# A change to a kernel

A Trainium2 kernel in raw Bass. Each change is traced through the code before it is run; then its result is given, and at the end why.

## The inputs

From the reference program:

~~~python
D_MODEL = 1024
BATCH = 1
SEQ = 128
DEPTH = 1
DEC_BATCH = 1
DEC_SEQ = 512
PAST_LEN = 128
GRID_W = 64
Q_BLOCK = 128
RMS_EPS = 1e-6
ROPE_THETA = 10000.0
N_MOD = 6
H_A = 8
KV_A = 2
HD_A = 128
H_B = 8
Q_LORA = 256
KV_LORA = 128
NOPE_B = 128
ROPE_B = 64
VD_B = 128
N_EXPERTS = 64
TOP_K = 8
N_GROUPS = 8
TOPK_GROUPS = 4
D_EXPERT = 256
D_SHARED = 256
ROUTED_SCALE = 2.5
EXPERT_BLOCK = 128
IN_SIZES = (H_A * HD_A, KV_A * HD_A, KV_A * HD_A, Q_LORA, KV_LORA, ROPE_B, D_MODEL, D_MODEL)
D_IN = H_A * HD_A + 2 * KV_A * HD_A + Q_LORA + KV_LORA + ROPE_B + 2 * D_MODEL
kernel_name = 'hybrid_gqa_mla_moe_diffusion_step'
~~~

The reference program's inputs, by name, type and shape:

~~~text
x_prompt: float32 [1, 128, 1024]
x_sample: float32 [1, 512, 1024]
c: float32 [1, 1024]
cache_gqa_k: float32 [1, 1, 2, 128, 128]
cache_gqa_v: float32 [1, 1, 2, 128, 128]
cache_mla_ckv: float32 [1, 1, 128, 128]
cache_mla_krope: float32 [1, 1, 128, 64]
c_ctx: float32 [1024]
w_mod: float32 [1, 1024, 6144]
b_mod: float32 [1, 6144]
norm1_g: float32 [1, 1024]
norm2_g: float32 [1, 1024]
w_in: float32 [1, 1024, 4032]
gqa_qn: float32 [1, 128]
gqa_kn: float32 [1, 128]
mla_qa_g: float32 [1, 256]
mla_kva_g: float32 [1, 128]
w_qb: float32 [1, 256, 1536]
w_kvb: float32 [1, 128, 2048]
mla_qn_nope: float32 [1, 128]
mla_qn_rope: float32 [1, 64]
mla_kn_nope: float32 [1, 128]
mla_kn_rope: float32 [1, 64]
w_oa: float32 [1, 1024, 1024]
w_ob: float32 [1, 1024, 1024]
w_out: float32 [1, 1024, 1024]
w_router: float32 [1, 1024, 64]
router_bias: float32 [1, 64]
w_e1: float32 [1, 64, 1024, 256]
w_e3: float32 [1, 64, 1024, 256]
w_e2: float32 [1, 64, 256, 1024]
w_s1: float32 [1, 1024, 256]
w_s3: float32 [1, 1024, 256]
w_s2: float32 [1, 256, 1024]
~~~

## The kernel

This version passes the check below. Parts that the changes do not touch are left out, as marked.

~~~python
from contextlib import ExitStack
import numpy as np
# ... lines 3 to 8 stand in the diff
AX_X = mybir.AxisListType.X
P = 128
D = 1024
SEQ, LAT, PAST = 128, 512, 128
TOK = SEQ + LAT
NT = TOK // P
KT = D // P
GRID_W = 64
EPS = 1e-6
THETA = 10000.0
N_MOD = 6
HA, KVA, HD = 8, 2, 128
HB, QL, KVL, NOPE, ROPE, VD = 8, 256, 128, 128, 64, 128
KEYS = TOK + PAST
NK = KEYS // P
NE, TOPK, NG, TOPG = 64, 8, 8, 4
FE = 256
ROUTED_SCALE = 2.5
BIG = 1e30
OVF = TOK * TOPK // P
NBLK = NE + OVF
RING = 4
C_QA, C_KA, C_VA = 0, 1024, 1280
C_CQ, C_CKV, C_KR = 1536, 1792, 1920
C_GA, C_GB = 1984, 3008
ZN = C_GA - C_KA
Z_K, Z_V, Z_CQ, Z_CKV, Z_KR = 0, 256, 512, 768, 896
# ... lines 36 to 46 stand in the diff
            v = v.rearrange("p (a b c) -> p a b c", a=shape[0], b=shape[1])
        return v
def program(nc, I, O, S):
    ctx = ExitStack()
    with ctx:
        build(nc, I, O, S, ctx)
def build(nc, I, O, S, ctx):
    def sb(name, shape, dt=F32):
        return ctx.enter_context(nc.sbuf_tensor(name, shape, dt))
    def sem(name):
# ... lines 57 to 63 stand in the diff
    ident = sb("ident", [P, P])
    cols = sb("cols", [P, 84])
    modc = sb("modc", [P, 16, 2])
    small = sb("small", [P, 128])
    nhalf = sb("nhalf", [P, 16])
    psum = ctx.enter_context(nc.psum_tensor("psum", [P, 4096], F32))
    def bank(b, n=1):
        return psum[:, b * 512:(b + n) * 512]
    CqA = mem.at(M_TB, NT, HD)
    SqA = mem.at(M_TB + 640, NT, HD)
    CkA = mem.at(M_TB + 1280, NT, HD)
    SkA = mem.at(M_TB + 1920, NT, HD)
    CqB = mem.at(M_TB + 2560, NT, ROPE)
    SqB = mem.at(M_TB + 2880, NT, ROPE)
    CkB = mem.at(M_TB + 3200, NT, ROPE)
    SkB = mem.at(M_TB + 3520, NT, ROPE)
    kTA = mem.at(M_TB + 3840, KVA, KEYS)
    vA = mem.at(M_TB + 5376, NK, KVA, HD)
    krT = mem.at(M_TB + 6912, KEYS, rows=ROPE)
    cqT = mem.at(M_TB + 7680, 2, TOK)
    ckvT = mem.at(M_TB + 8960, KEYS)
# ... lines 85 to 111 left out
    rows = mem.at(M_SC + 5120, 128, rows=84)
    xt = mem.at(M_SC, NT, D)
    sqd = mem.at(M_SC + 5248, D)
    gA = mem.at(M_R + 6144 + 7680, 4, HD)
    gB = mem.at(M_R + 6144 + 7680 + 512, 4, ROPE)
    wmod = [mem.at(M_OA + 4096 * b, KT, 512) for b in range(4)]
    wz = mem.at(M_R + 6144, KT, ZN)
    w_mod_v = I["w_mod"][0].rearrange("(k p) n -> p k n", p=P)
    w_in_v = I["w_in"][0].rearrange("(k p) n -> p k n", p=P)
    pm = bank(7)[:, 0:32].rearrange("p (c y) -> p c y", y=2)
    modr = mem.at(M_SC + 6272, 4, 512, rows=2)
    class Chain:
        def __init__(self, eng, s, n=0):
            self.eng, self.s, self.n = eng, s, n
        def __call__(self, ins):
            self.n = self.n + 1
            ins.then_inc(self.s, 1)
            self.eng.wait_ge(self.s, self.n)
    with nc.Block() as block:
        @block.sync
        def _(sp):
            sp.dma_start(rows[0:8, :], I["c_ctx"].rearrange("(k p) -> k p", p=P)).then_inc(s_rows, 16)
            sp.dma_start(rows[8:16, :], I["c"].rearrange("a (k p) -> (a k) p", p=P)).then_inc(s_rows, 16)
            sp.dma_start(rows[16:64, :], I["b_mod"].rearrange("a (k p) -> (a k) p", p=P)).then_inc(s_rows, 16)
            sp.dma_start(rows[64:72, :], I["norm1_g"].rearrange("a (k p) -> (a k) p", p=P)).then_inc(s_rows, 16)
            sp.dma_start(rows[72:80, :], I["norm2_g"].rearrange("a (k p) -> (a k) p", p=P)).then_inc(s_rows, 16)
            sp.dma_start(rows[80:82, :], I["mla_qa_g"].rearrange("a (k p) -> (a k) p", p=P)).then_inc(s_rows, 16)
            sp.dma_start(rows[82:83, :], I["mla_qn_nope"]).then_inc(s_rows, 16)
            sp.dma_start(rows[83:84, :], I["mla_kn_nope"]).then_inc(s_rows, 16)
# ... lines 141 to 149 left out
            for n, (dst, src, w) in enumerate((
# ... lines 151 to 153 left out
                sp.dma_start(dst[:, 0, :], src.to_broadcast([P, w])).then_inc(s_gain, 16)
                sp.dma_start(dst[:, 1, 0:h], src[:, h:w].to_broadcast([P, h])).then_inc(s_gain, 16)
                sp.dma_start(dst[:, 1, h:w], src[:, 0:h].to_broadcast([P, h])).then_inc(s_gain, 16)
            for dst, src in ((CqA, I["cos_a"]), (SqA, I["sin_a"]), (CqB, I["cos_b"]), (SqB, I["sin_b"])):
                sp.dma_start(dst, src.rearrange("(t p) w -> p t w", p=P)).then_inc(s_tabs, 16)
            sp.dma_start(wz, w_in_v[:, :, C_KA:C_GA]).then_inc(s_wz, 16)
        @block.gpsimd
        def _(pool):
            pool.memset(nhalf[:, :], -0.5).then_inc(s_p, 1)
            pool.memset(invlen[:, 0:2], 1.0 / HD).then_inc(s_p, 1)
            pool.memset(invlen[:, 2:3], 1.0 / QL).then_inc(s_p, 1)
            pool.memset(invlen[:, 3:4], 1.0 / KVL).then_inc(s_p, 1)
            pool.memset(invlen[:, 4:5], 1.0 / ROPE).then_inc(s_p, 1)
            pool.wait_ge(s_sqx, NT)
            pool.wait_ge(s_p, 5)
            pool.tensor_scalar(ss, ss, 1.0 / D, EPS, ALU.mult, ALU.add).then_inc(s_p, 1)
            pool.wait_ge(s_p, 6)
            pool.tensor_tensor(rstd, ss, nhalf[:, 0:NT], ALU.pow).then_inc(s_rstd, 1)
        @block.scalar
        def _(act):
            act.wait_ge(s_rows, 16 * 8)
            act.activation(rows[0:16, :], rows[0:16, :], ACT.Silu).then_inc(s_silu, 1)
            for t in range(NT):
                act.wait_ge(s_x[t], 16)
                if t:
                    act.wait_ge(s_sqx, t)
                act.activation(sqd, xt[:, t, :], ACT.Square, accum_out=ss[:, t:t + 1]).then_inc(s_sqx, 1)
            for c in range(4):
                act.wait_ge(s_mod1, c + 1)
                act.activation(modr[:, c, :], bank(c)[0:2, :], ACT.Copy).then_inc(s_modr, 1)
            act.wait_ge(s_A1, 3)
            for t in range(NT):
                y = min(t, 1)
                act.wait_ge(s_xT, t + 1)
                for k in range(4, 8):
                    ins = act.activation(hT[:, k, t * P:(t + 1) * P],
                                         bank(2 * (t % 2) + 1)[:, (k - 4) * P:(k - 3) * P], ACT.Identity,
                                         bias=modc[:, k, y:y + 1], scale=A1[:, k, y:y + 1])
                ins.then_inc(s_xeA, 1)
        @block.vector
        def _(dve):
# ... lines 195 to 212 left out
            for t in range(NT):
                y = min(t, 1)
                dve.wait_ge(s_xT, t + 1)
                for k in range(4):
                    ins = dve.tensor_scalar(hT[:, k, t * P:(t + 1) * P],
                                            bank(2 * (t % 2))[:, k * P:(k + 1) * P],
                                            A1[:, k, y:y + 1], modc[:, k, y:y + 1], ALU.mult, ALU.add)
                ins.then_inc(s_xeV, 1)
        @block.tensor
        def _(pe):
            pe.wait_ge(s_const, 16)
            pe.wait_ge(s_silu, 1)
            pe.transpose(bank(6)[:, 0:84], rows[0:84, :], ident[0:84, 0:84]).then_inc(s_rowsT, 1)
            pe.wait_ge(s_cols, 1)
            for c in range(4):
                for k in range(KT):
                    if k % (KT // 2) == 0:
                        pe.wait_ge(s_wm[2 * c + min(k, 1)], 16)
                    mm = pe.matmul(bank(c)[0:2, :], cols[:, k:k + 9:8], wmod[c][:, k, :],
                                   start=(k == 0), stop=(k == KT - 1))
                mm.then_inc(s_mod1, 1)
# ... lines 234 to 243 left out
                for k in range(KT):
                    tr = pe.transpose(bank(2 * (t % 2), 2)[:, k * P:(k + 1) * P],
                                      xt[:, t, k * P:(k + 1) * P], ident[:, :])
                tr.then_inc(s_xT, 1)
    zs = [mem.at(M_SC + 960 * b, ZN) for b in range(2)]
    zq = [mem.at(M_SC + 1920 + 960 * b, ZN) for b in range(2)]
    zn = [mem.at(M_SC + 3840 + 960 * b, ZN) for b in range(2)]
    rot = mem.at(M_SC + 5760, 256)
    kgB = mem.at(M_SC + 6016, KVL)
# ... lines 253 to 258 stand in the diff
    s_z = sem("s_z")
    s_zs = sem("s_zs")
    s_zq = sem("s_zq")
    s_zm = sem("s_zm")
    s_zr = sem("s_zr")
    s_zn = sem("s_zn")
    s_zT = sem("s_zT")
    s_zeV, s_zeA = sem("s_zeV"), sem("s_zeA")
    s_cache = sem("s_cache")
# ... lines 268 to 273 left out
    def project_gqa(pe, h, t):
        for k in range(KT):
            mm = pe.matmul(pZ[:, t * P:(t + 1) * P], hT[:, k, t * P:(t + 1) * P],
                           wq[:, k, bass.ds(h * HD, HD)], start=(k == 0), stop=(k == KT - 1))
        return mm
    def project_mla(pe, h, t):
        w = NOPE + ROPE
        for k in range(2):
            pe.matmul(pZ[:, t * P:(t + 1) * P], cqT[:, k, t * P:(t + 1) * P],
                      wqb[:, k, bass.ds(h * w, NOPE)], start=(k == 0), stop=(k == 1))
        for k in range(2):
            mm = pe.matmul(pZ[:, 640 + t * ROPE:640 + (t + 1) * ROPE], cqT[:, k, t * P:(t + 1) * P],
                           wqb[:, k, bass.ds(h * w + NOPE, ROPE)], start=(k == 0), stop=(k == 1))
        return mm
    with nc.Block() as block:
        @block.sync
        def _(sp):
            for g in range(KVA):
                sp.dma_start(cache[:, g * HD:(g + 1) * HD], I["cache_gqa_k"][0, 0, g]).then_inc(s_cache, 16)
                sp.dma_start(vA[:, 1, g, :], I["cache_gqa_v"][0, 0, g]).then_inc(s_vc, 16)
            sp.dma_start(cache[:, 256:384], I["cache_mla_ckv"][0, 0]).then_inc(s_cache, 16)
            sp.dma_start(cache[:, 384:448], I["cache_mla_krope"][0, 0]).then_inc(s_cache, 16)
            sp.dma_start(kgB, I["mla_kva_g"].to_broadcast([P, KVL])).then_inc(s_cache, 16)
            sp.dma_start(wq, w_in_v[:, :, C_QA:C_KA]).then_inc(s_wq, 16)
            sp.dma_start(wkvb, I["w_kvb"][0]).then_inc(s_wkvb, 16)
            sp.wait_ge(s_zn, 1)
            for g in range(KVA):
                sp.dma_start(O["gk"][0, 0, g], zn[0][:, Z_K + g * HD:Z_K + (g + 1) * HD]).then_inc(s_out, 16)
                sp.dma_start(O["gv"][0, 0, g], vA[:, 0, g, :]).then_inc(s_out, 16)
            sp.dma_start(O["ckv"][0, 0], zn[0][:, Z_CKV:Z_CKV + KVL]).then_inc(s_out, 16)
            sp.dma_start(O["kr"][0, 0], zn[0][:, Z_KR:Z_KR + ROPE]).then_inc(s_out, 16)
            sp.wait_ge(s_out, 16 * 6)
        @block.tensor
        def _(pe):
            pe.wait_ge(s_wz, 16)
            def project(t):
# ... lines 310 to 312 left out
                for c0, c1, bb in ((0, 512, b), (512, ZN, b + 1)):
                    for k in range(KT):
                        mm = pe.matmul(bank(bb)[:, 0:c1 - c0], hT[:, k, t * P:(t + 1) * P], wz[:, k, c0:c1],
                                       start=(k == 0), stop=(k == KT - 1))
                mm.then_inc(s_z, 1)
            def turn(t):
                if t < NT:
                    pe.wait_ge(s_zn, t + 1)
                    src = [zn[t % 2][:, o:o + w] for o, w in ((0, P), (P, P), (Z_CQ, P), (Z_CQ + P, P),
                                                              (Z_CKV, P), (Z_KR, ROPE))]
                    at = [0, 1, 2, 3, 4, 5]
                else:
                    pe.wait_ge(s_cache, 16 * 5)
                    src = [cache[:, o:o + w] for o, w in ((0, P), (P, P), (256, P), (384, ROPE))]
# ... lines 327 to 330 left out
                for a, s in zip(at, src):
# ... lines 332 to 345 left out
        def _(act):
            def take(t):
# ... lines 348 to 350 left out
                act.activation(zs[t % 2], psum[:, 1024 * (t % 2):1024 * (t % 2) + ZN], ACT.Copy).then_inc(s_zs, 1)
                act.wait_ge(s_zs, t + 1)
                act.activation(vA[:, key_col(t) // P, :, :].rearrange("p g d -> p (g d)"),
                               zs[t % 2][:, Z_V:Z_V + 256], ACT.Copy)
                act.activation(zq[t % 2], zs[t % 2], ACT.Square).then_inc(s_zq, 1)
            def untangle(t):
                act.wait_ge(s_zT, t + 1)
                c = key_col(t) if t < NT else P
                act.activation(ckvT[:, c:c + P], bank(5)[:, 0:P], ACT.Copy)
                act.activation(krT[:, c:c + P], bank(5)[0:ROPE, P:2 * P], ACT.Copy).then_inc(s_zeA, 1)
# ... lines 361 to 368 left out
        def _(pool):
            for t in range(NT):
                pool.wait_ge(s_zm, t + 1)
                pool.tensor_scalar(ss, ss, EPS, None, ALU.add).then_inc(s_p2, 1)
                pool.wait_ge(s_p2, t + 1)
                pool.tensor_tensor(rstd, ss, nhalf[:, 0:5], ALU.pow).then_inc(s_zr, 1)
        @block.vector
        def _(dve):
# ... lines 377 to 381 left out
            for q, k, raw, g, w, scale in ((CqA, CkA, CqA, gA, HD, SCALE_A), (SqA, SkA, SqA, gA, HD, SCALE_A),
                                           (CqB, CkB, CqB, gB, ROPE, SCALE_B), (SqB, SkB, SqB, gB, ROPE, SCALE_B)):
                swapped = int(raw is SqA or raw is SqB)
                chain(dve.tensor_tensor(k, raw, over(g[:, 2 + swapped, :], w), ALU.mult))
                chain(dve.tensor_tensor(q, raw, over(g[:, swapped, :], w), ALU.mult))
# ... lines 387 to 424 left out
            def untangle(t):
                dve.wait_ge(s_zT, t + 1)
                c = key_col(t) if t < NT else P
                ins = dve.tensor_copy(kTA[:, :, c:c + P], bank(4)[:, 0:256].rearrange("p (g d) -> p g d", g=KVA))
                if t < NT:
                    for j in range(2):
                        ins = dve.tensor_scalar(cqT[:, j, t * P:(t + 1) * P], bank(4)[:, (2 + j) * P:(3 + j) * P],
                                                cols[:, 80 + j:81 + j], None, ALU.mult)
                ins.then_inc(s_zeV, 1)
# ... lines 434 to 443 left out
    qTh = mem.at(M_SC + 2560, TOK)
    qrT = mem.at(M_SC + 3200, TOK, rows=ROPE)
# ... lines 446 to 450 left out
    rsum = small[:, 56:61]
    rinv = small[:, 64:69]
    hss = small[:, 72:82]
    hrs = small[:, 88:98]
    MODS = 4
    wmh = mem.at(M_OB + KT * HA * HD, KT, 512)
    modrow = mem.at(M_R + 11264, MODS * D, rows=2)
    gainrow = mem.at(M_R + 11264 + MODS * D, D, rows=2)
    pM = bank(7)[0:2, :]
# ... lines 460 to 467 stand in the diff
    def attend(kind, oT, kT_of, v_of):
        mla = kind == "b"
        names = ("S", "nm", "exp", "ri", "pn", "T", "TeV", "TeA", "Z", "sq", "ss", "ms", "rs", "qn", "rot", "q",
                 "QT", "qe", "O", "Oe", "C", "Ce", "vh", "qr") + (() if mla else ("wm", "br", "M", "Me", "mr"))
        s = {n: nc.alloc_semaphore(name=f"s_{kind}_{n}") for n in names}
        nh = HA
        NS = 2 if mla else 1
        with nc.Block() as block:
# ... lines 476 to 483 stand in the diff
                    sp.dma_start(modrow, I["b_mod"][:, 2 * D:6 * D].to_broadcast([2, MODS * D])).then_inc(s["br"], 16)
                    sp.dma_start(gainrow, I["norm2_g"].to_broadcast([2, D])).then_inc(s["br"], 16)
                    sp.dma_start(wmh, w_mod_v[:, :, 2 * D:2 * D + 512]).then_inc(s["wm"], 16)
                    with sp.Fori(1, nh) as h:
                        sp.wait_ge(s["M"], h)
                        sp.dma_start(wmh, w_mod_v[:, :, bass.ds(h * 512 + 2 * D, 512)]).then_inc(s["wm"], 16)
                    sp.wait_ge(s["mr"], 1)
                    sp.dma_start(S["mod_rows"].rearrange("(v y) d -> y v d", y=2),
                                 modrow.rearrange("y (v d) -> y v d", v=MODS)).then_inc(s_mrow, 16)
                    sp.wait_ge(s_mrow, 16)
            @block.tensor
            def _(pe):
                def project(h, t):
                    mm = (project_mla if mla else project_gqa)(pe, h, t)
                    if t == NT - 1:
                        mm.then_inc(s["Z"], 1)
# ... lines 500 to 511 left out
                def scores(h, t):
# ... lines 513 to 519 left out
                    parts = [(0, 0, P)] if t == 0 else [(0, 2 * P, LAT), (LAT, P, P)]
                    for o, c, w in parts:
                        mm = pe.matmul(pS[:, o:o + w], q, kT(c, w), start=True, stop=not mla)
                        if mla:
                            mm = pe.matmul(pS[:, o:o + w], r, krT[:, c:c + w], start=False, stop=True)
                    mm.then_inc(s["S"], 1)
# ... lines 526 to 534 left out
                def values(h, t):
# ... lines 536 to 545 left out
                    for j, kt in enumerate(KEY_TILES):
                        mm = pe.matmul(pO[:, (t - 1) * P:t * P], vh[:, kt, :], pT[:, j, (t - 1) * P:t * P],
                                       start=(j == 0), stop=(j == 4))
                    if t == NT - 1:
                        mm.then_inc(s["O"], 1)
                def modulation(h, part):
                    if part == 0:
                        pe.wait_ge(s["wm"], 16 * (h + 1))
                        pe.wait_ge(s["Ce"], h + 1)
                    for k in range(4 * part, 4 * part + 4):
                        mm = pe.matmul(pM, cols[:, k:k + 9:8], wmh[:, k, :], start=(k == 0), stop=(k == KT - 1))
                    if part == 1:
                        mm.then_inc(s["M"], 1)
# ... lines 559 to 581 left out
                with pe.Fori(0, nh - 1) as h:
# ... lines 583 to 585 left out
            def _(act):
# ... lines 587 to 590 left out
                def take_q(h):
                    act.wait_ge(s["QT"], h + 1)
                    if mla:
                        act.activation(qTh, pZ[:, 0:TOK], ACT.Copy, scale=qk_gain).then_inc(s["qe"], 1)
                    else:
                        act.activation(qTh, pZ[:, 0:TOK], ACT.Copy).then_inc(s["qe"], 1)
                def take_r(h):
                    act.wait_ge(s["qr"], h + 1)
                    act.activation(qrT, pZ[0:ROPE, 0:TOK], ACT.Copy).then_inc(s["qe"], 1)
                def take_p(h, t):
                    act.wait_ge(s["T"], NT * h + t + 1)
                    act.activation(pT[:, 4, (t - 1) * P:t * P], pT_ps[:, 512:640], ACT.Copy).then_inc(s["TeA"], 1)
                def head(h, more):
                    for t in range(NT):
                        w = P if t == 0 else 640
                        if t == 3:
                            act.wait_ge(s["C"], h + 1)
                            act.activation(oT[:, bass.ds(h, 1), 0:P].rearrange("p a t -> p (a t)"), pC, ACT.Copy)\
# ... lines 609 to 624 left out
                    act.activation(oT[:, bass.ds(h, 1), P:TOK].rearrange("p a t -> p (a t)"), pO,
                                   ACT.Copy).then_inc(s["Oe"], 1)
# ... lines 627 to 631 left out
                with act.Fori(0, nh - 1) as h:
# ... lines 633 to 635 left out
            def _(pool):
                ns = NT * NS
                def prep(h):
                    pool.wait_ge(s["ms"], h + 1)
                    pool.tensor_tensor(hrs[:, 0:ns], hss[:, 0:ns], nhalf[:, 0:ns], ALU.pow).then_inc(s["rs"], 1)
                def copy_v(h):
                    pool.tensor_copy(vh, v_of(h)).then_inc(s["vh"], 1)
                prep(0)
                copy_v(0)
                with pool.Fori(0, nh - 1) as h:
                    prep(h + 1)
                    pool.wait_ge(s["O"], h + 1)
                    copy_v(h + 1)
            @block.vector
            def _(dve):
# ... lines 651 to 657 left out
                def sums(h):
                    dve.wait_ge(s["sq"], h + 1)
                    a = hz[:, 0:640].rearrange("p (t d) -> p t d", t=NT)
                    ins = dve.tensor_reduce(hss[:, 0:NT], a, AX_X, ALU.add)
                    if mla:
                        b = hz[:, 640:960].rearrange("p (t d) -> p t d", t=NT)
                        ins.then_inc(s["ss"], 1)
# ... lines 665 to 670 left out
                    else:
                        ins.then_inc(s["ss"], 1)
# ... lines 673 to 683 left out
                def rotate(h, part):
                    if part == 0:
# ... lines 686 to 711 left out
                def take_mod(h):
                    dve.wait_ge(s["M"], h + 1)
                    row = modrow[:, bass.ds(h * 512, 512)]
# ... lines 715 to 738 left out
                with dve.Fori(0, nh - 1) as h:
# ... lines 740 to 746 left out
        nc.clear_and_free_semaphores(list(s.values()))
        nc.all_engine_barrier()
    def kT_gqa(h):
        return lambda c, w: kTA[:, h // (HA // KVA), c:c + w] if isinstance(h, int) else \
            kTA[:, bass.ds(h // (HA // KVA), 1), c:c + w].rearrange("p a k -> p (a k)")
    def v_gqa(h):
        if isinstance(h, int):
            return vA[:, :, h // (HA // KVA), :]
        return vA[:, :, bass.ds(h // (HA // KVA), 1), :].rearrange("p k a d -> p k (a d)")
    attend("a", oA, kT_gqa, v_gqa)
    kB = mem.at(M_R, HB, KEYS)
    vB = mem.at(M_R + 6144, NK, HB, VD)
# ... lines 759 to 764 left out
    KV = NOPE + VD
    pKV = [psum[:, 1536 * b:1536 * (b + 1)].rearrange("p (k c) -> p k c", c=KV) for b in range(2)]
    pKT = psum[:, 3072:3072 + KEYS]
    with nc.Block() as block:
        @block.sync
        def _(sp):
            sp.dma_start(wqb, I["w_qb"][0].rearrange("(k p) n -> p k n", p=P)).then_inc(s_wqb, 16)
        @block.tensor
        def _(pe):
            pe.wait_ge(s_wkvb, 16)
            def expand(h, b, first=False):
                if not first:
                    pe.wait_ge(sk["v"], h)
                for kt in range(NK):
                    mm = pe.matmul(pKV[b][:, kt, :], ckvT[:, kt * P:(kt + 1) * P], wkvb[:, bass.ds(h * KV, KV)],
                                   start=True, stop=True)
                mm.then_inc(sk["kv"], 1)
# ... lines 782 to 788 left out
            with pe.Fori(0, HB // 2 - 1) as i:
# ... lines 790 to 800 left out
        def _(act):
            def squares(h, b):
                act.wait_ge(sk["kv"], h + 1)
                act.activation(kz[b].rearrange("p (k d) -> p k d", k=NK), pKV[b][:, :, 0:NOPE], ACT.Square)\
                   .then_inc(sk["sq"], 1)
            def take_v(h, b):
                act.wait_ge(sk["kn"], h + 1)
                act.activation(vB[:, :, bass.ds(h, 1), :].rearrange("p k a d -> p k (a d)"), pKV[b][:, :, NOPE:KV],
                               ACT.Copy).then_inc(sk["v"], 1)
            act.sem_inc(sk["v"], 1)
            squares(0, 0)
            with act.Fori(0, HB // 2 - 1) as i:
                for b in range(2):
                    squares(2 * i + b + 1, 1 - b)
                    take_v(2 * i + b, b)
            squares(HB - 1, 1)
            take_v(HB - 2, 0)
            take_v(HB - 1, 1)
        @block.gpsimd
        def _(pool):
            with pool.Fori(0, HB // 2) as i:
                for b in range(2):
                    pool.wait_ge(sk["ms"], 2 * i + b + 1)
                    pool.tensor_tensor(krs[b], kss[b], nhalf[:, 0:NK], ALU.pow).then_inc(sk["rs"], 1)
        @block.vector
        def _(dve):
# ... lines 827 to 836 left out
            def take(h):
                dve.wait_ge(sk["T"], h + 1)
                dve.tensor_copy(kB[:, bass.ds(h, 1), :].rearrange("p a k -> p (a k)"), pKT).then_inc(sk["e"], 1)
# ... lines 840 to 843 left out
            with dve.Fori(0, HB // 2 - 1) as i:
                for b in (1, 0):
                    h = 2 * i + 2 - b
                    norm(h, b)
                    take(h - 1)
                    sums(h + 1, 1 - b)
            norm(HB - 1, 1)
            take(HB - 2)
            take(HB - 1)
# ... lines 853 to 928 stand in the diff
    xres = [mem.at(M_TB + 5120 + 1024 * b, D) for b in range(2)]
    h2 = mem.at(M_TB + 7168, D)
    h2p = mem.at(M_TB + 8192, D)
    wr = mem.at(M_OB + 3072, KT, NE)
    rbias = mem.at(M_SC + 8392, NE)
    sc = mem.at(M_OB + 3584, NT, NE)
    RS1, RS2 = small[:, 0:1], small[:, 1:2]
    sel = mem.at(M_OB + 3904, NT, NE)
    wn = mem.at(M_OB + 4224, NT, NE)
    rsc = mem.at(M_OB + 4544, 576)
# ... lines 939 to 941 left out
    cst = sb("cst", [P, 128 + 128 + 64 + 64 + 1 + 64 + 64])
# ... lines 943 to 947 left out
    tabs = mem.at(M_TB + 9288, NBLK + RING, 4).bitcast(I32)
    w13 = [mem.at(M_R + 6144 * ((u + 1) % RING), 2, KT, FE) for u in range(RING)]
    w2 = [mem.at(M_R + 6144 * ((u + 1) % RING) + 4096, 2, D) for u in range(RING)]
    SH = RING - 1
# ... lines 952 to 966 left out
    def select(dve, t):
# ... lines 968 to 970 left out
        for g in range(NG):
            ins = dve.max(gm8[:, g, :], bia[:, g * 8:g * 8 + 8])
        chain(ins)
# ... lines 974 to 997 left out
    with nc.Block() as block:
        @block.sync
        def _(sp):
            sp.wait_ge(s_mrow, 16)
            sp.dma_start(xres[0], I["x_prompt"][0]).then_inc(s_xr[0], 16)
            for r, a in enumerate((2, 3, 6, 7, 4, 5, 0, 1)):
# ... lines 1004 to 1008 left out
            for a, n in enumerate(("w_s1", "w_s3")):
# ... lines 1010 to 1023 left out
        def _(pe):
            pe.wait_ge(s_wout, 16)
            def out_proj(t):
                if t >= 2:
                    pe.wait_ge(sr["x"], 2 * (t - 2) + 2)
                for c in range(2):
                    for k in range(KT):
                        mm = pe.matmul(bank(2 * (t % 2) + c), mT[:, k, t * P:(t + 1) * P],
                                       wout[:, k, c * 512:(c + 1) * 512], start=(k == 0), stop=(k == KT - 1))
                mm.then_inc(sr["a"], 1)
# ... lines 1034 to 1041 left out
            def router(t):
# ... lines 1043 to 1048 left out
                for k in range(KT):
                    mm = pe.matmul(bank(6)[:, t * NE:(t + 1) * NE], h2T[:, k, t * P:(t + 1) * P], wr[:, k, :],
                                   start=(k == 0), stop=(k == KT - 1))
                mm.then_inc(sr["lg"], 1)
# ... lines 1053 to 1060 left out
        def _(act):
            for t in range(NT):
                act.wait_ge(sr["x"], 2 * t + 2)
                if t >= 1:
                    act.wait_ge(sr["hp"], t)
                    act.wait_ge(s_hp, 16 * t)
                act.activation(h2p, x1[:, t, :], ACT.Square, accum_out=RS1).then_inc(sr["sq"], 1)
                act.wait_ge(sr["h"], 2 * t + 2)
                act.activation(h2p.rearrange("q (k p) -> q k p", k=KT), h2.rearrange("q (p k) -> q k p", k=KT),
                               ACT.Copy).then_inc(sr["hp"], 1)
                act.wait_ge(sr["T"], t + 1)
                act.activation(h2T[:, 4:8, t * P:(t + 1) * P], bank(5).rearrange("p (k t) -> p k t", k=4), ACT.Copy)\
                   .then_inc(sr["teA"], 1)
                act.wait_ge(sr["lg"], t + 1)
                act.activation(sc[:, t, :], bank(6)[:, t * NE:(t + 1) * NE], ACT.Sigmoid).then_inc(sr["sc"], 1)
        @block.gpsimd
        def _(pool):
            for t in range(NT):
                pool.wait_ge(sr["sq"], t + 1)
                pool.tensor_scalar(RS1, RS1, 1.0 / D, EPS, ALU.mult, ALU.add).then_inc(sr["ms"], 1)
                pool.wait_ge(sr["ms"], t + 1)
                pool.tensor_tensor(RS2, RS1, nhalf[:, 0:1], ALU.pow).then_inc(sr["rs"], 1)
# ... lines 1083 to 1109 left out
    ysh = mem.at(M_OA + 2048, NT, D)
    B0 = M_TB + 5120
# ... lines 1112 to 1115 left out
    def rv(n, *shape):
        off = n * 320
        v = rt[:, off:off + int(np.prod(shape))]
# ... lines 1119 to 1126 left out
    eqb = mem.at(M_OB + 2048, TOPK * NE)
    ove = sb("ove", [1, P], I32)
    nblk = sb("nblk", [1, 1], I32)
# ... lines 1130 to 1147 left out
    def load_w13(sp, n, u):
        for a in range(2):
            sp.dma_start(w13[u][:, a], w13_src[a][:, bass.ds(n, 1)].rearrange("p e k n -> p (e k) n"))\
              .then_inc(s_w13[u], 16)
    def load_w2(sp, n, u):
        sp.dma_start(w2[u], w2_src[:, bass.ds(n, 1)].rearrange("p e f n -> p (e f) n")).then_inc(s_w2[u], 16)
    xg = [mem.at(B0 + 768 + 1024 * b, D) for b in range(2)]
    xT = mem.at(B0 + 2816, KT, P)
    yb = mem.at(M_OB + 2560, D)
    held = sb("held", [1, 2])
    gi = [sb(f"gi{b}", [P, 1], I32) for b in range(2)]
    si = sb("si", [P, 1], I32)
# ... lines 1160 to 1164 left out
    def wslot(tab, n, w):
        return tab[:, bass.ds(n, 1), w:w + 1].rearrange("p n w -> p (n w)")
    with nc.Block() as block:
        @block.sync
        def _(sp):
            for u in range(SH):
                load_w13(sp, u, u)
                load_w2(sp, u, u)
            for t in range(NT - 1):
                sp.wait_ge(sh["ye"], t + 1)
                sp.dma_start(S["sums"][t * P:(t + 1) * P, :], ysh[:, t, :]).then_inc(s_acc, 16)
            sp.wait_ge(s_tsc, 16 * NT * TOPK)
            sp.dma_start(tabs[:, 0:NBLK, :], S["slots"].rearrange("(p n) w -> p n w", n=NBLK)).then_inc(s_tab, 16)
            sp.wait_ge(sh["ye"], NT)
            sp.dma_start(S["sums"][(NT - 1) * P:NT * P, :], ysh[:, NT - 1, :]).then_inc(s_acc, 16)
        @block.tensor
        def _(pe):
            def up(t):
                if t >= 1:
                    pe.wait_ge(sh["g"], t)
                for k in range(KT):
                    mm = pe.matmul(bank(0).rearrange("p (a n) -> p a n", a=2), h2T[:, k, t * P:(t + 1) * P],
                                   w13[SH][:, :, k, :], start=(k == 0), stop=(k == KT - 1))
                mm.then_inc(sh["h"], 1)
# ... lines 1189 to 1193 left out
            def down(t):
# ... lines 1195 to 1197 left out
                for c in range(2):
                    for f in range(2):
                        mm = pe.matmul(bank(2 + c), gT[:, f, :], w2[SH][:, f, c * 512:(c + 1) * 512],
                                       start=(f == 0), stop=(f == 1))
                mm.then_inc(sh["y"], 1)
# ... lines 1203 to 1206 left out
            for t in range(NT):
                for a in range(t + 1):
                    mm = pe.matmul(bank(4)[:, t * NE:(t + 1) * NE], tri if a == t else ones, sel[:, a, :],
                                   start=(a == 0), stop=(a == t))
            mm.then_inc(s_pos, 1)
            for t in range(NT):
                mm = pe.matmul(bank(5)[0:NE, 0:1], sel[:, t, :], ones[:, 0:1], start=(t == 0), stop=(t == NT - 1))
            mm.then_inc(s_cnt, 1)
# ... lines 1215 to 1227 left out
        def _(act):
            def silu(t):
                act.wait_ge(sh["h"], t + 1)
                act.activation(hs, bank(0)[:, 0:FE], ACT.Silu).then_inc(sh["si"], 1)
            silu(0)
            for t in range(NT):
                act.wait_ge(sh["T"], t + 1)
                act.activation(gT.rearrange("p f t -> p (f t)"), bank(1)[:, 0:256], ACT.Copy).then_inc(sh["te"], 1)
                if t + 1 < NT:
                    act.wait_ge(sh["g"], t + 1)
                    silu(t + 1)
                act.wait_ge(sh["y"], t + 1)
                act.activation(ysh[:, t, :], bank(2, 2), ACT.Copy).then_inc(sh["ye"], 1)
        @block.gpsimd
        def _(pool):
            pool.wait_ge(s_tin, 16)
            for n in range(NT * TOPK):
                if n % TOPK == 0:
                    pool.wait_ge(s_k8, 2 * (n // TOPK + 1))
                pool.indirect_dma_start(out=S["slots"], out_offset=bass.IndirectOffsetOnAxis(ap=kidx[:, n:n + 1], axis=0),
                                        in_=recs[:, n, :], in_offset=None,
                                        bounds_check=P * NBLK - 1, oob_is_err=False).then_inc(s_tsc, 16)
            pool.wait_ge(s_tab, 16)
            pool.wait_ge(s_hp, 16 * NT)
            pool.wait_ge(se["z"], 2)
            for n in range(2):
                pool.tensor_copy(gi[n][:, :], wslot(tabs, n, 0)).then_inc(se["gi"], 1)
                pool.wait_ge(se["gi"], n + 1)
                pool.indirect_dma_start(out=xg[n], out_offset=None, in_=S["h2"],
                                        in_offset=bass.IndirectOffsetOnAxis(ap=gi[n][:, 0:1], axis=0),
                                        bounds_check=TOK - 1, oob_is_err=False).then_inc(s_xg[n], 16)
# ... lines 1259 to 1319 left out
    with nc.Block() as block:
        def run(eng, step, total=None):
# ... lines 1322 to 1371 left out
        def _(pool):
# ... lines 1373 to 1375 left out
            def step(n, i, u, guard):
                first = isinstance(n, int)
                def gather():
# ... lines 1379 to 1384 left out
                    pool.indirect_dma_start(out=xg[u % 2], out_offset=None, in_=S["h2"],
                                            in_offset=bass.IndirectOffsetOnAxis(ap=gi[u % 2][:, 0:1], axis=0),
                                            bounds_check=TOK - 1, oob_is_err=False).then_inc(s_xg[u % 2], 16)
                def scatter():
# ... lines 1389 to 1397 left out
                    pool.indirect_dma_start(out=S["sums"], out_offset=bass.IndirectOffsetOnAxis(ap=si[:, 0:1], axis=0),
                                            in_=yb, in_offset=None, compute_op=ALU.add,
                                            bounds_check=TOK - 1, oob_is_err=False).then_inc(s_sc, 16)
# ... lines 1401 to 1405 left out
        def _(pe):
            def step(n, i, u, guard):
# ... lines 1408 to 1412 left out
                def down():
# ... lines 1414 to 1419 left out
                    for c in range(2):
                        for f in range(2):
                            mm = pe.matmul(pY[:, c * 512:(c + 1) * 512], gT[:, f, :],
                                           w2[v][:, f, c * 512:(c + 1) * 512], start=(f == 0), stop=(f == 1))
                    mm.then_inc(se["y"], 1)
# ... lines 1425 to 1429 left out
                def up():
# ... lines 1431 to 1433 left out
                    for k in range(KT):
                        mm = pe.matmul(pH.rearrange("p (a n) -> p a n", a=2), xT[:, k, :], w13[u][:, :, k, :],
                                       start=(k == 0), stop=(k == KT - 1))
                    mm.then_inc(se["u"], 1)
# ... lines 1438 to 1496 left out
        def _(sp):
            for t in range(NT):
                sp.dma_start(yt[:, t, :], S["sums"][t * P:(t + 1) * P, :]).then_inc(s_yt[t], 16)
        @block.scalar
        def _(act):
            for t in range(NT):
                act.wait_ge(s_cc, t + 1)
                dst = O["yp"][0] if t == 0 else O["ys"][0, (t - 1) * P:t * P, :]
                act.dma_start(dst, yt[:, t, :]).then_inc(s_fin, 16)
            act.wait_ge(s_fin, 16 * NT)
        @block.vector
        def _(dve):
            for t in range(NT):
                r = yt[:, t, :]
                dve.wait_ge(s_yt[t], 16)
                dve.tensor_tensor(r, r, g2b[:, min(t, 1), :], ALU.mult).then_inc(s_cb, 1)
                dve.wait_ge(s_cb, t + 1)
                dve.tensor_tensor(r, r, x1[:, t, :], ALU.add).then_inc(s_cc, 1)
# ... lines 1515 to 1553 left out
def kernel(**inputs):
# ... lines 1555 to 1557 left out
    arrays, ins = {}, {}
    for name, a in [(n, inputs[n]) for n in _INS] + list(constants().items()):
        a = np.ascontiguousarray(a)
        arrays[f"in_{name}"] = a
        ins[name] = nc.dram_tensor(f"in_{name}", a.shape, mybir.dt.from_np(a.dtype), kind="ExternalInput").ap()
    outs = {n: nc.dram_tensor(f"out_{n}", s, F32, kind="ExternalOutput").ap() for n, s in _OUTS}
    scratch = {
        "mod_rows": nc.dram_tensor("mod_rows", [8, D], F32, kind="Internal").ap(),
        "h2": nc.dram_tensor("h2", [TOK, D], F32, kind="Internal").ap(),
        "slots": nc.dram_tensor("slots", [P * NBLK, 4], I32, kind="Internal").ap(),
        "sums": nc.dram_tensor("sums", [TOK, D], F32, kind="Internal").ap(),
# ... lines 1569 to 1572 left out
~~~

## The check

Each version is built for the chip and then run in the instruction-level simulator with its race detector on. The run must end, and the outputs must be finite and agree with the reference within bounds. A version can fail by a data race, a semaphore race, a deadlock, NaN or inf, wrong values, a read of memory that it has not written, or a refusal by the build. The simulator fills memory that was never written with NaN and refuses most reads of bytes that still belong to an earlier tile.

## Change 1, to the kernel above

~~~diff
--- before.py
+++ after.py
@@ -3,6 +3,7 @@
 import concourse.bass as bass
 from concourse import mybir
 F32 = mybir.dt.float32
+F32R = mybir.dt.float32r
 I32 = mybir.dt.int32
 ALU = mybir.AluOpType
 ACT = mybir.ActivationFunctionType
@@ -36,11 +37,12 @@
 def key_col(t):
     return 0 if t == 0 else P * (t + 1)
 class Mem:
-    def __init__(self, tensor):
-        self.t = tensor
+    def __init__(self, first, second, border):
+        self.tensors, self.border = (first, second), border
     def at(self, off, *shape, rows=P):
         n = int(np.prod(shape))
-        v = self.t[0:rows, off:off + n]
+        t, base = (self.tensors[0], 0) if off < self.border else (self.tensors[1], self.border)
+        v = t[0:rows, off - base:off - base + n]
         if len(shape) == 2:
             v = v.rearrange("p (a b) -> p a b", a=shape[0])
         if len(shape) == 3:
@@ -57,7 +59,8 @@
         return ctx.enter_context(nc.semaphore(name))
     M_H, M_OA, M_OB, M_R, M_SC, M_TB = 0, 5120, 10240, 15360, 31744, 40320
     M_END = M_TB + 9728
-    mem = Mem(sb("mem", [P, M_END]))
+    mem_at = -(-nc.sbuf_base // 32) * 32
+    mem = Mem(sb("mem_h", [P, M_OA]), sb("mem", [P, M_END - M_OA]), M_OA)
     hT = mem.at(M_H, KT, TOK)
     oA = mem.at(M_OA, HA, TOK)
     oB = mem.at(M_OB, HB, TOK)
@@ -253,6 +256,7 @@
     cache = mem.at(M_SC + 6144, 448)
     wq = mem.at(M_OB, KT, HA * HD)
     wqb = mem.at(M_R + 12288, 2, HB * (NOPE + ROPE))
+    wkvb_at = -(-nc.sbuf_base // 32) * 32
     wkvb = sb("wkvb", [P, HB * (NOPE + VD)])[:, :]
     s_wqb = sem("s_wqb")
     s_wkvb = sem("s_wkvb")
@@ -460,8 +464,8 @@
     PROJECT = ((0, 1), (2, 3), (4,), (), ())
     s_mrow = sem("s_mrow")
     KEY_TILES = [2, 3, 4, 5, 1]
-    wm = [[mem.at(M_R + 4096 * b + 1024 * q, KT, P) if b or q > 1 else
-           wkvb[:, 1024 * q:1024 * (q + 1)].rearrange("p (k n) -> p k n", k=KT) for q in range(4)] for b in range(2)]
+    wraw = [wkvb.rearrange("p (q k n) -> p q k n", q=2, k=KT),
+            mem.at(M_TB + 4096, 2048).rearrange("p (q k n) -> p q k n", q=2, k=KT)]
     w_oa_v = I["w_oa"][0].rearrange("(k p) n -> p k n", p=P)
     w_ob_v = I["w_ob"][0].rearrange("(k p) n -> p k n", p=P)
     s_mwf = sem("s_mwf")
@@ -476,8 +480,8 @@
             if mla:
                 @block.sync
                 def _(sp):
-                    for wt, w, c in ((wm[0][0], w_in_v, C_GA), (wm[0][1], w_oa_v, 0)):
-                        sp.dma_start(wt, w[:, :, c:c + P]).then_inc(s_mwf, 16)
+                    for q, w, c in ((0, w_in_v, C_GA), (1, w_oa_v, 0)):
+                        sp.dma_start(wraw[0][:, q], w[:, :, c:c + P]).then_inc(s_mwf, 16)
             else:
                 @block.sync
                 def _(sp):
@@ -853,76 +857,133 @@
     attend("b", oB,
            lambda h: (lambda c, w: kB[:, bass.ds(h, 1), c:c + w].rearrange("p a k -> p (a k)")),
            lambda h: vB[:, :, bass.ds(h, 1), :].rearrange("p k a d -> p k (a d)"))
-    mT = mem.at(M_R + 8192, KT, TOK)
+    HALF = TOK // 2
+    def parts(name, byte):
+        return nc.alloc_sbuf_tensor_at(name, [P, KT, TOK], F32R, offset=byte)
+    def wparts(name, byte):
+        return nc.alloc_sbuf_tensor_at(name, [P, 2, KT, P], F32R, offset=byte)
+    hHi, hLo = parts("h_hi", mem_at + 4 * M_R), parts("h_lo", mem_at + 4 * M_H)
+    oAHi, oALo = parts("oa_hi", mem_at + 4 * (M_R + 5120)), parts("oa_lo", mem_at + 4 * M_OA)
+    oBHi, oBLo = parts("ob_hi", mem_at + 4 * M_OA), parts("ob_lo", mem_at + 4 * M_OB)
+    mT = mem.at(M_R + 10240, KT, TOK)
+    whi = [wparts(f"w_hi{b}", mem_at + 4 * (M_TB + 2048 * b)) for b in range(2)]
+    wlo = [wparts("w_lo0", wkvb_at), wparts("w_lo1", mem_at + 4 * (M_TB + 4096))]
     wout = mem.at(M_SC, KT, D)
-    HALF = TOK // 2
-    sig = [mem.at(M_TB + 640 * b, 2, HALF) for b in range(2)]
-    mx = [mem.at(M_TB + 1280 + 640 * b, 2, HALF) for b in range(2)]
+    sig = [mem.at(M_TB + 6144 + HALF * f, HALF) for f in range(2)]
+    part = [mem.at(M_TB + 6784 + HALF * f, HALF) for f in range(2)]
     s_mw = [sem(f"s_mw{b}") for b in range(2)]
     s_wout = sem("s_wout")
-    names = ("mm", "sig", "x", "m")
-    sg = {n: [sem(f"s_g_{n}{f}") for f in range(2)] for n in names}
+    names = ("wh", "wl", "xh", "xl", "g", "mm", "sig", "x", "m")
+    sg = {n: sem(f"s_g_{n}") for n in names}
     with nc.Block() as block:
+        def over_chunks(eng, do):
+            for phase in range(2):
+                do(phase, 8 * phase, 0, 0)
+                do(phase, 8 * phase + 1, 1, 1)
+                with eng.Fori(1, KT // 2) as i:
+                    for b in range(2):
+                        do(phase, 2 * i + 8 * phase + b, 2 * i + b, b)
         @block.sync
         def _(sp):
-            def load(j, b, skip=0):
-                for q, (w, c) in list(enumerate(((w_in_v, C_GA), (w_oa_v, 0), (w_in_v, C_GB), (w_ob_v, 0))))[skip:]:
-                    sp.dma_start(wm[b][q], w[:, :, bass.ds(j * P + c, P)]).then_inc(s_mw[b], 16)
-            load(0, 0, 2)
-            load(1, 1)
-            sp.dma_start(wout, I["w_out"][0].rearrange("(k p) n -> p k n", p=P)).then_inc(s_wout, 16)
-            with sp.Fori(1, KT // 2) as i:
-                for b in range(2):
-                    sp.wait_ge(sg["mm"][1], 2 * i - 1 + b)
-                    load(2 * i + b, b)
+            def load(phase, c, j, b):
+                if isinstance(c, int) and c == 0:
+                    return
+                if not (isinstance(c, int) and c == 1):
+                    sp.wait_ge(sg["mm"], c - 1)
+                for q, (w, o) in enumerate((((w_in_v, C_GA), (w_oa_v, 0)), ((w_in_v, C_GB), (w_ob_v, 0)))[phase]):
+                    sp.dma_start(wraw[b][:, q], w[:, :, bass.ds(j * P + o, P)]).then_inc(s_mw[b], 16)
+                if isinstance(c, int) and c == 1:
+                    sp.dma_start(wout, I["w_out"][0].rearrange("(k p) n -> p k n", p=P)).then_inc(s_wout, 16)
+            over_chunks(sp, load)
         @block.tensor
         def _(pe):
-            def chunk(i, b, first):
-                if not (first and b == 0):
-                    pe.wait_ge(s_mw[b], 64 * (i + 1) - (0 if b else 32))
-                for f in range(2):
-                    if not first:
-                        pe.wait_ge(sg["m"][f], 2 * i + b)
-                    for q, src in enumerate((hT, oA, hT, oB)):
-                        if first and b == 0 and f == 0 and q in (0, 2):
-                            if q == 0:
-                                pe.wait_ge(s_mwf, 32)
-                            else:
-                                pe.wait_ge(s_mw[0], 32)
+            def chunk(phase, c, j, b):
+                pe.wait_ge(sg["wl"], c + 1)
+                if not (isinstance(c, int) and c < 2):
+                    pe.wait_ge(sg["m"], 2 * c - 2)
+                for q, (hi, lo) in enumerate((((hHi, hLo), (oAHi, oALo)), ((hHi, hLo), (oBHi, oBLo)))[phase]):
+                    for f in range(2):
+                        cols_ = slice(f * HALF, (f + 1) * HALF)
+                        out = bank(4 * b + 2 * q + f)[:, 0:HALF]
                         for k in range(KT):
-                            mm = pe.matmul(bank(4 * f + q)[:, 0:HALF], wm[b][q][:, k, :],
-                                           src[:, k, f * HALF:(f + 1) * HALF], start=(k == 0), stop=(k == KT - 1))
-                    mm.then_inc(sg["mm"][f], 1)
-            chunk(0, 0, True)
-            chunk(0, 1, False)
-            with pe.Fori(1, KT // 2) as i:
-                for b in range(2):
-                    chunk(i, b, False)
+                            if isinstance(c, int) and j == 0 and f == 0 and (phase == 0 or q == 1):
+                                pe.wait_ge(sg["xl"], 8 * (q + phase) + k + 1)
+                            pe.matmul(out, whi[b][:, q, k, :], hi[:, k, cols_], start=(k == 0), stop=False)
+                            pe.matmul(out, whi[b][:, q, k, :], lo[:, k, cols_], start=False, stop=False)
+                            mm = pe.matmul(out, wlo[b][:, q, k, :], hi[:, k, cols_], start=False,
+                                           stop=(k == KT - 1))
+                    mm.then_inc(sg["g" if q == 0 else "mm"], 1)
+            over_chunks(pe, chunk)
         @block.scalar
         def _(act):
-            def gates(j, f, first):
-                act.wait_ge(sg["mm"][f], j + 1)
-                if not first:
-                    act.wait_ge(sg["m"][f], j)
-                for g in range(2):
-                    ins = act.activation(sig[f][:, g, :], bank(4 * f + 2 * g)[:, 0:HALF], ACT.Sigmoid)
-                ins.then_inc(sg["sig"][f], 1)
-            for f in range(2):
-                gates(0, f, True)
-            with act.Fori(1, KT) as j:
+            def weights_hi(c, b):
+                if isinstance(c, int) and c == 0:
+                    act.wait_ge(s_mwf, 32)
+                elif b == 0:
+                    act.wait_ge(s_mw[0], 16 * c)
+                else:
+                    act.wait_ge(s_mw[1], 16 * (c + 1))
+                act.activation(whi[b][:, :, :, :], wraw[b], ACT.Copy).then_inc(sg["wh"], 1)
+            def rows_hi(hi, raw):
+                for k in range(KT):
+                    act.activation(hi[:, k, :], raw[:, k, :], ACT.Copy).then_inc(sg["xh"], 1)
+            def do(phase, c, j, b, last=False):
+                if isinstance(c, int) and c == 0:
+                    weights_hi(0, 0)
+                    rows_hi(hHi, hT)
+                    rows_hi(oAHi, oA)
+                if isinstance(c, int) and c == 8:
+                    act.wait_ge(sg["mm"], 8)
+                    rows_hi(oBHi, oB)
+                if not last:
+                    weights_hi(c + 1, 1 - b)
+                act.wait_ge(sg["g"], c + 1)
+                if not (isinstance(c, int) and c == 0):
+                    act.wait_ge(sg["m"], 2 * c)
                 for f in range(2):
-                    gates(j, f, False)
+                    ins = act.activation(sig[f], bank(4 * b + f)[:, 0:HALF], ACT.Sigmoid)
+                ins.then_inc(sg["sig"], 1)
+            for phase in range(2):
+                do(phase, 8 * phase, 0, 0)
+                do(phase, 8 * phase + 1, 1, 1)
+                with act.Fori(1, KT // 2 - phase) as i:
+                    for b in range(2):
+                        do(phase, 2 * i + 8 * phase + b, 2 * i + b, b)
+            do(1, 14, 6, 0)
+            do(1, 15, 7, 1, last=True)
+        @block.gpsimd
+        def _(pool):
+            def weights_lo(phase, c, j, b):
+                pool.wait_ge(sg["wh"], c + 1)
+                pool.tensor_tensor(wlo[b][:, :, :, :], wraw[b], whi[b][:, :, :, :].bitcast(F32), ALU.subtract).then_inc(sg["wl"], 1)
+            over_chunks(pool, weights_lo)
         @block.vector
         def _(dve):
-            with dve.Fori(0, KT) as j:
+            def rows_lo(n, hi, lo, raw):
+                for k in range(KT):
+                    dve.wait_ge(sg["xh"], 8 * n + k + 1)
+                    dve.tensor_tensor(lo[:, k, :], raw[:, k, :], hi[:, k, :].bitcast(F32), ALU.subtract).then_inc(sg["xl"], 1)
+            def combine(phase, c, j, b):
+                if isinstance(c, int) and c == 0:
+                    rows_lo(0, hHi, hLo, hT)
+                    rows_lo(1, oAHi, oALo, oA)
+                if isinstance(c, int) and c == 8:
+                    rows_lo(2, oBHi, oBLo, oB)
+                dve.wait_ge(sg["sig"], c + 1)
+                dve.wait_ge(sg["mm"], c + 1)
                 for f in range(2):
-                    dve.wait_ge(sg["sig"][f], j + 1)
-                    for g in range(2):
-                        dve.tensor_tensor(mx[f][:, g, :], sig[f][:, g, :], bank(4 * f + 2 * g + 1)[:, 0:HALF],
-                                          ALU.mult).then_inc(sg["x"][f], 1)
-                    dve.wait_ge(sg["x"][f], 2 * j + 2)
-                    dve.tensor_tensor(mT[:, bass.ds(j, 1), f * HALF:(f + 1) * HALF].rearrange("p a t -> p (a t)"),
-                                      mx[f][:, 0, :], mx[f][:, 1, :], ALU.add).then_inc(sg["m"][f], 1)
+                    m = mT[:, bass.ds(j, 1), f * HALF:(f + 1) * HALF].rearrange("p a t -> p (a t)")
+                    y = bank(4 * b + 2 + f)[:, 0:HALF]
+                    if phase == 0:
+                        dve.tensor_tensor(m, sig[f], y, ALU.mult).then_inc(sg["m"], 1)
+                    else:
+                        dve.tensor_tensor(part[f], sig[f], y, ALU.mult).then_inc(sg["x"], 1)
+                if phase == 1:
+                    dve.wait_ge(sg["x"], 2 * c - 14)
+                    for f in range(2):
+                        m = mT[:, bass.ds(j, 1), f * HALF:(f + 1) * HALF].rearrange("p a t -> p (a t)")
+                        dve.tensor_tensor(m, m, part[f], ALU.add).then_inc(sg["m"], 1)
+            over_chunks(dve, combine)
     modb = mem.at(M_OA, 8, D)
     h2T = hT
     x1 = mem.at(M_TB, NT, D)
~~~

### Trace

1. The hunks in order.
- `F32R` is added as a dtype.
- `Mem` holds two tensors, split at `border`.
- `mem_at` is `nc.sbuf_base` rounded up to 32. `mem_h` is [P, 5120] and `mem` is [P, 44928].
- `wkvb_at` is taken just before `sb("wkvb", ...)`.
- `wm` becomes `wraw`: slot 0 is `wkvb`, slot 1 is `M_TB + 4096`, 2048 words each.
- The early load on `s_mwf` fills `wraw[0][:, q]`.
- The merge block is rewritten: float32r tensors `hHi`, `hLo`, `oAHi`, `oALo`, `oBHi`, `oBLo`, `whi`, `wlo` at fixed bytes; `mT`, `sig`, `part` moved; 16 chunks `c`, banks `4*b + 2*q + f`; semaphores wh, wl, xh, xl, g, mm, sig, x, m; a new GpSimd block.

2. Addresses, in words. `hHi` 15360–20480, `oAHi` 20480–25600, `mT` 25600–30720, `wout` 31744–39936, `whi[0]` 40320–42368, `whi[1]` 42368–44416, `wraw[1]` and `wlo[1]` 44416–46464, `sig` 46464–47104, `part` 47104–47744. Only the named aliases overlap: `hLo` on `hT`, `oALo` and `oBHi` on `oA`, `oBLo` on `oB`, `wlo[b]` on `wraw[b]`. `mem_h` holds 20480 bytes, a multiple of 32, so `mem` follows it without a gap if allocation is consecutive. Total space is unchanged. The printed `mem.at` views starting below 5120 end at 5120.

3. Weight ring. SP loads chunk `c` into `wraw[b]` after `sg["mm"] >= c - 1`, so chunk c−2's matmuls, the readers of `wlo[b]`, are complete. `s_mw[1]` reaches 32, 64, … 256 at c = 1, 3, … 15, which is `16 * (c + 1)`. `s_mw[0]` reaches 32, 64, … 224 at c = 2, 4, … 14, which is `16 * c`. Each waited value covers both DMAs, and the next pair is issued only after the matmuls of chunk c, which follow that wait. The counts agree.

4. Is `whi[1 - b]` overwritten while PE reads it? `weights_hi(c + 1, 1 - b)` waits for the DMA of chunk c+1, issued after `mm >= c`, so chunk c−1 is finished. Pool's read for chunk c−1 precedes those matmuls through `sg["wl"]`. For c+1 = 1 there is no earlier reader. Pool waits `wh >= c + 1` before its in-place subtract, which orders it after ACT's read of `wraw[b]`.

5. Activation parts. `xh` runs 1–8, 9–16, 17–24. `rows_lo(n)` waits `8 * n + k + 1`. PE waits `xl >= 8 * (q + phase) + k + 1`: 1–8 and 9–16 at c = 0, 17–24 at c = 8, q = 1. `oBHi` overwrites `oALo` after `act.wait_ge(sg["mm"], 8)`, when phase 0 is complete. These match.

6. PSUM and `sig`. PE waits `m >= 2c - 2`, so DVE has finished chunk c−2 in the same four banks, and DVE waited on `sig` for it. `m` rises by 2 per chunk in both phases, to 32. In phase 1 the adds wait `x >= 2c - 14`: 2 at c = 8, 16 at c = 15, matching two increments per chunk. ACT reads banks `4b`, `4b+1` after `g`, while PE writes `4b+2`, `4b+3`. ACT rewrites `sig` after `m >= 2c`. `part` is rewritten after `sig >= c + 1`, which follows `m >= 2c`, closing that write-after-read. Each group starts with `start=(k == 0)` in its own bank, 256 columns wide.

7. Deadlock at c = 8? ACT issues `weights_hi(8)` in `do(7)`, needing `mm >= 7`, which needs `wl >= 7` and `m >= 10`, both supplied earlier. ACT then waits `mm >= 8`, runs `rows_hi(oBHi)`, then `weights_hi(9)`, whose DMA needs `mm >= 8`. DVE runs `rows_lo(2)` before waiting on `sig >= 9`. ACT's loop covers c = 0–7, 8, 9, 10–13, 14, 15. No cycle forms.

8. Arithmetic. The product is `whi·hi + whi·lo + wlo·hi`. If the write rounds to float32r, only the small `wlo·lo` term is lost. If it does not round, the low parts are zero. Phase 0 gives `sigmoid(gate A)·yA`, phase 1 adds the B term, as in the old code.

9. Who writes each name before it is read? `hLo` is written as `h_lo` by DVE while reading `hT` under `mem_h`, element for element in place. `wlo[0]` is written as `w_lo0` over `wkvb`. At c = 2 the DMA rewrites those bytes as `wkvb` before ACT reads them. Later, `h2T = hT` is written under `mem_h` again, and `modb` is loaded over `oBHi`. `x1` lies over `whi`, and `xres` at `M_TB + 5120` is loaded by DMA. Each printed read has a writer under its own name. In the in-place subtract the read precedes the write within one instruction.

10. Operand legality. float32r appears as output of an ACT `Copy`, a DVE `tensor_tensor` and a GpSimd `tensor_tensor`. The Trainium skill, "DMA: Bandwidth & Descriptors", says a DMA into a float32r destination always casts and needs SWDGE. SP's loads target the float32 names `wkvb` and `mem`, so no cast is requested. GpSimd touches only SBUF. DVE reads one PSUM input per instruction, and all operands start at partition 0. All fixed offsets are multiples of 32 bytes.

11. Does the build accept float32 writers on bytes that a float32r matmul reads? `wlo[b]` shares bytes with the float32 DMA destination `wraw[b]`. The split of `mem_h` from `mem` separates the tensor under `hLo`, but `oALo`, `oBLo` and `wlo[1]` still alias `mem`. Every float32r operand of a matmul is written under its own float32r name by a compute engine. Whether GpSimd may produce float32r, and whether tensors at overlapping fixed offsets are accepted, the Trainium skill does not say.

12. Entry to the block. `hHi` and `oAHi` overwrite `kB` and `vB`, and `whi` overwrites the rotary tables. `attend` ends with `nc.all_engine_barrier()`, which orders these writes. The `s_mwf` wait of 32 moved from PE to ACT, and Pool and PE inherit it through `wh` and `wl`. `wout` loads into scratch after that barrier and is awaited by `pe.wait_ge(s_wout, 16)`. The removed per-half waits on `sg["m"][f]` and `sg["mm"][f]` are replaced by those in steps 3 and 6.

13. Weighing. No printed line shows a race, a miscount or a cycle. The riskiest new access is ACT's write of `oBHi` over `oALo`, closed by `act.wait_ge(sg["mm"], 8)`. The next is the DMA into `wraw[b]` over `wlo[b]`, closed by `sp.wait_ge(sg["mm"], c - 1)`. The remaining risk lies in the build's treatment of float32r and of aliased tensors, which the printed lines do not decide. The forecast is a pass, with a build refusal as the likeliest alternative.

Verdict before the run: it passes the check (chance of passing: 57 in 100).

### Result

The version passed the check.

## Why change 1 passed

A near version read memory that it had not written, or went out of bounds:

~~~text
RuntimeError: Attempt to read data for sbuf tensor w_raw0_2395 (id: 16) accessed memory that's potentially conflicting with
  - wkvb (line 56, 
~~~

From that version to this one (the hunks that bear on the fault; 2 others are left out):

~~~diff
--- before.py
+++ after.py
@@ -858,11 +859,8 @@
            lambda h: vB[:, :, bass.ds(h, 1), :].rearrange("p k a d -> p k (a d)"))
     HALF = TOK // 2
-    def parts(name, byte, dt=F32R):
-        return nc.alloc_sbuf_tensor_at(name, [P, KT, TOK], dt, offset=byte)
-    def wparts(name, byte, dt=F32R):
-        return nc.alloc_sbuf_tensor_at(name, [P, 2, KT, P], dt, offset=byte)
-    hRaw = parts("h_raw", mem_at + 4 * M_H, F32)
-    oARaw, oBRaw = parts("oa_raw", mem_at + 4 * M_OA, F32), parts("ob_raw", mem_at + 4 * M_OB, F32)
-    wRaw = [wparts("w_raw0", wkvb_at, F32), wparts("w_raw1", mem_at + 4 * (M_TB + 4096), F32)]
+    def parts(name, byte):
+        return nc.alloc_sbuf_tensor_at(name, [P, KT, TOK], F32R, offset=byte)
+    def wparts(name, byte):
+        return nc.alloc_sbuf_tensor_at(name, [P, 2, KT, P], F32R, offset=byte)
     hHi, hLo = parts("h_hi", mem_at + 4 * M_R), parts("h_lo", mem_at + 4 * M_H)
     oAHi, oALo = parts("oa_hi", mem_at + 4 * (M_R + 5120)), parts("oa_lo", mem_at + 4 * M_OA)
@@ -926,5 +924,5 @@
                 else:
                     act.wait_ge(s_mw[1], 16 * (c + 1))
-                act.activation(whi[b][:, :, :, :], wRaw[b][:, :, :, :], ACT.Copy).then_inc(sg["wh"], 1)
+                act.activation(whi[b][:, :, :, :], wraw[b], ACT.Copy).then_inc(sg["wh"], 1)
             def rows_hi(hi, raw):
                 for k in range(KT):
@@ -933,9 +931,9 @@
                 if isinstance(c, int) and c == 0:
                     weights_hi(0, 0)
-                    rows_hi(hHi, hRaw)
-                    rows_hi(oAHi, oARaw)
+                    rows_hi(hHi, hT)
+                    rows_hi(oAHi, oA)
                 if isinstance(c, int) and c == 8:
                     act.wait_ge(sg["mm"], 8)
-                    rows_hi(oBHi, oBRaw)
+                    rows_hi(oBHi, oB)
                 if not last:
                     weights_hi(c + 1, 1 - b)
@@ -958,5 +956,5 @@
             def weights_lo(phase, c, j, b):
                 pool.wait_ge(sg["wh"], c + 1)
-                pool.tensor_tensor(wlo[b][:, :, :, :], wRaw[b][:, :, :, :], whi[b][:, :, :, :].bitcast(F32), ALU.subtract).then_inc(sg["wl"], 1)
+                pool.tensor_tensor(wlo[b][:, :, :, :], wraw[b], whi[b][:, :, :, :].bitcast(F32), ALU.subtract).then_inc(sg["wl"], 1)
             over_chunks(pool, weights_lo)
         @block.vector
@@ -968,8 +966,8 @@
             def combine(phase, c, j, b):
                 if isinstance(c, int) and c == 0:
-                    rows_lo(0, hHi, hLo, hRaw)
-                    rows_lo(1, oAHi, oALo, oARaw)
+                    rows_lo(0, hHi, hLo, hT)
+                    rows_lo(1, oAHi, oALo, oA)
                 if isinstance(c, int) and c == 8:
-                    rows_lo(2, oBHi, oBLo, oBRaw)
+                    rows_lo(2, oBHi, oBLo, oB)
                 dve.wait_ge(sg["sig"], c + 1)
                 dve.wait_ge(sg["mm"], c + 1)
~~~

The most fragile place is the aliasing. `wlo[0]` is allocated at `wkvb_at`, on the bytes of `wkvb`, and `hLo`, `oALo`, `oBLo` lie on `hT`, `oA`, `oB`. The deciding rule comes from the check and the message, not from a skill page: the simulator refuses most reads under one tensor name of bytes that still belong to another.

This version reads each raw operand under the name that wrote it. The DMA fills `wraw[0][:, q]`, a view of `wkvb`, and `act.activation(whi[b][:, :, :, :], wraw[b], ACT.Copy)` reads that view. Pool's subtract reads `wraw[b]` and writes `wlo[b]` before PE reads that name. From chunk 2 on, the DMA rewrites `wraw[b]` after `sp.wait_ge(sg["mm"], c - 1)`.

The near version, whose loads no printed hunk changes, read `wRaw[b]`, with slot 0 made by `wparts("w_raw0", wkvb_at, F32)`, which no printed line writes. The message names that pair of tensors, `w_raw0_2395` and `wkvb`. It names no instruction. The read is likely `weights_hi(0, 0)`, since Pool's read waits for `sg["wh"]`. `hRaw`, `oARaw` and `oBRaw` were likewise read without a writer of their own and would likely be refused next (not run).

On a chip those aliases would likely address the intended bytes (not run). The pass settles nothing about float32r there.

The trace in hindsight. One number is false: step 6 calls each group 256 columns wide, but `HALF = TOK // 2` is 320. That still fits one bank of 512 columns, so nothing depended on it. Step 9 decided it by asking who writes each name before it is read, which is the property the near version lacked. Step 13 ranked two semaphore-closed overwrites as riskiest and left this out of its ranking.

The recount confirms `s_mw[0]` at 224 for c = 14, `s_mw[1]` at 256 for c = 15, `x` at 16 and `m` at 32.

Step 9 rested on left-out lines for the writers of `modb`, `x1` and `xres[1]`. Step 2 assumed consecutive allocation. The result settles step 11's doubts for the build and simulator only: GpSimd's float32r output and the overlapping fixed-offset tensors were accepted.

To carry over. When a change adds an `alloc_sbuf_tensor_at` alias over bytes of an existing tensor, check for each read under the new name that an ordered write under that same name comes first. Data written earlier should be read under the tensor name that wrote it.
